# A change to a kernel

A Trainium2 kernel in Tile. Each change is traced through the code before it is run; then its result is given, and at the end why.

## The inputs

From the reference program:

~~~python
D_MODEL = 1024
BATCH = 1
SEQ = 1024
DEPTH = 2
GRID_W = 64
CTX_LEN = 256
HEAD_DIM = 64
D_CONV = 512
CONV_K = 31
NA_HEADS = 8
NA_MAX_ROWS = 8
NA_COLS = 16
WA_HEADS = 8
WA_KV_HEADS = 2
WA_WINDOW = 128
WA_BLOCK = 128
ROPE_BASE = 10000.0
EPS = 1e-6
D_NA = NA_HEADS * HEAD_DIM
D_WA = WA_HEADS * HEAD_DIM
D_WA_KV = WA_KV_HEADS * HEAD_DIM
SPLIT_SIZES = (2 * D_CONV, D_CONV, D_NA, D_NA, D_NA, D_NA, D_WA, D_WA_KV, D_WA_KV, D_WA, 3 * D_MODEL)
D_IN = sum(SPLIT_SIZES)
SPLIT_POINTS = tuple(int(v) for v in np.cumsum(SPLIT_SIZES)[:-1])
SPLIT_STARTS = (0,) + SPLIT_POINTS
kernel_name = 'hybrid_conv_natten_swa_prefix_dit_block'
_drawn_inputs = setup_inputs
def setup_inputs(seed: int = 0) -> dict:
    key = jax.random.key(seed)
    ks = jax.random.split(key, 24)
    L = DEPTH
    def nrm(k, shape, s):
        return jax.random.normal(k, shape, jnp.float32) * s
    return {
        'x': nrm(ks[0], (BATCH, SEQ, D_MODEL), 1.0),
        'c': nrm(ks[1], (BATCH, D_MODEL), 1.0),
        'ctx': nrm(ks[2], (BATCH, CTX_LEN, D_MODEL), 1.0),
        'c_ctx': nrm(ks[3], (D_MODEL,), 1.0),
        'norm_g': 1.0 + nrm(ks[4], (L, D_MODEL), 0.02),
        'w_ada': nrm(ks[5], (L, D_MODEL, 3 * D_MODEL), 0.5 * D_MODEL ** -0.5),
        'b_ada': nrm(ks[6], (L, 3 * D_MODEL), 0.02),
        'w_in': nrm(ks[7], (L, D_MODEL, D_IN), D_MODEL ** -0.5),
        'conv_w': nrm(ks[8], (L, CONV_K, D_CONV), CONV_K ** -0.5),
        'conv_b': nrm(ks[9], (L, D_CONV), 0.02),
        'cln_g': 1.0 + nrm(ks[10], (L, D_CONV), 0.02),
        'cln_b': nrm(ks[11], (L, D_CONV), 0.02),
        'w_proj_a': nrm(ks[12], (L, D_CONV, D_MODEL), D_CONV ** -0.5),
        'na_q_norm': 1.0 + nrm(ks[13], (L, HEAD_DIM), 0.02),
        'na_k_norm': 1.0 + nrm(ks[14], (L, HEAD_DIM), 0.02),
        'na_rpb': nrm(ks[15], (L, NA_HEADS, 2 * NA_MAX_ROWS - 1, 2 * NA_COLS - 1), 0.1),
        'w_proj_b': nrm(ks[16], (L, D_NA, D_MODEL), D_NA ** -0.5),
        'wa_q_norm': 1.0 + nrm(ks[17], (L, HEAD_DIM), 0.02),
        'wa_k_norm': 1.0 + nrm(ks[18], (L, HEAD_DIM), 0.02),
        'wa_sink': nrm(ks[19], (L, WA_HEADS), 1.0),
        'w_proj_c': nrm(ks[20], (L, D_WA, D_MODEL), D_WA ** -0.5),
        'w_o': nrm(ks[21], (L, D_MODEL, D_MODEL), D_MODEL ** -0.5),
    }
def setup_inputs(seed=0):
    import zlib
    import numpy as np
    out = dict(_drawn_inputs(seed))
    spreads = {}
    factors = {'ctx': 4.247,
     'norm_g': 8.0,
     'b_ada': 5.991,
     'conv_b': 8.0,
     'cln_g': 8.0,
     'cln_b': 8.0,
     'na_q_norm': 8.0,
     'na_k_norm': 8.0,
     'na_rpb': 8.0,
     'wa_q_norm': 8.0,
     'wa_k_norm': 8.0,
     'wa_sink': 8.0}
    for name, (base, spread) in spreads.items():
        noise = np.random.default_rng([zlib.crc32(name.encode()), seed]).standard_normal(out[name].shape)
        drawn = base * np.exp(spread * noise) if base else spread * noise
        out[name] = jnp.asarray(drawn.astype(out[name].dtype))
    for name, factor in factors.items():
        out[name] = (out[name] * factor).astype(out[name].dtype)
    return out
~~~

## The kernel

This version passes the check below. Parts that the changes do not touch are left out, as marked.

~~~python
from contextlib import ExitStack
import numpy as np
import concourse.bass as bass
import concourse.tile as tile
from concourse import mybir
from concourse._compat import with_exitstack
F32 = mybir.dt.float32
F32R = mybir.dt.float32r
I32 = mybir.dt.int32
AF = mybir.ActivationFunctionType
ALU = mybir.AluOpType
AX = mybir.AxisListType
PSUM = bass.MemoryType.PSUM
DRAM = bass.MemoryType.DRAM
L = 2
D = 1024
S = 1024
NC = 256
T = S + NC
EPS = 1e-6
NEG = -3.0e38
FILL_NS = 2150.0
KC = 8
UW = 384
UC = 320
TAPS = 31
CPAD = 15
COL0 = (0, 8, 24, 32)
GROUPS = ((0, 512), (512, 512), (1024, 256))
# ... lines 30 to 39 left out
):
# ... lines 41 to 43 left out
    const = ctx.enter_context(tc.tile_pool(name="const", bufs=1))
    hpool = ctx.enter_context(tc.tile_pool(name="hpool", bufs=1))
    ps_mm = ctx.enter_context(tc.tile_pool(name="ps_mm", bufs=2, space=PSUM))
    ps_s = ctx.enter_context(tc.tile_pool(name="ps_s", bufs=1, space=PSUM))
    ps_t = ctx.enter_context(tc.tile_pool(name="ps_t", bufs=1, space=PSUM))
    ps_pv = ctx.enter_context(tc.tile_pool(name="ps_pv", bufs=1, space=PSUM))
    ps_tr = ctx.enter_context(tc.tile_pool(name="ps_tr", bufs=1, space=PSUM))
    dram = ctx.enter_context(tc.tile_pool(name="dram", bufs=1, space=DRAM))
    ident = const.tile([128, 128], F32, name="ident")
    nc.sync.dma_start(out=ident, in_=ident_in)
    ones = const.tile([128, 128], F32, name="ones")
    nc.vector.memset(ones, 1.0)
    mask_t = const.tile([128, 896], F32, name="mask_t")
    nc.sync.dma_start(out=mask_t, in_=wa_mask)
    c_t = const.tile([128, KC, 2], F32, name="c_t")
    nc.sync.dma_start(out=c_t, in_=cc)
    sc_t = const.tile([128, KC, 2], F32, name="sc_t")
    nc.scalar.activation(sc_t, c_t, AF.Tanh, scale=0.5)
    nc.vector.tensor_scalar(sc_t, sc_t, 0.5, 0.5, ALU.mult, ALU.add)
    nc.vector.tensor_tensor(sc_t, sc_t, c_t, ALU.mult)
    x1_d = dram.tile([KC, 128, T], F32, name="x1_d")
    glu_d = dram.tile([4, 128, T], F32, name="glu_d")
    cv_d = dram.tile([4, 128, T], F32, name="cv_d")
    act_d = {br: dram.tile([4, 128, T], F32, name=f"act_{br}_d") for br in "abc"}
    v_d = [[dram.tile([T, 256 if u < 4 else 128], F32, name=f"v_d{l}{u}") for u in range(6)] for l in range(L)]
    qk_d = [[dram.tile([T, 256 if u < 4 else UC], F32, name=f"qk_d{l}{u}") for u in range(6)] for l in range(L)]
    def dump(name, ap):
        if dbg is not None and name in dbg:
            nc.sync.dma_start(out=dbg[name], in_=ap)
    def rsqrt(pool, v, y, tagp):
        shape = list(v.shape)
        a = pool.tile(shape, F32, tag=tagp + "_a", name=tagp + "_a")
        nc.vector.tensor_scalar(a.bitcast(I32), v.bitcast(I32), 1, None, ALU.logical_shift_right)
        nc.vector.tensor_scalar(y.bitcast(I32), a.bitcast(I32), -1, 0x5F3759DF - (1 << 31), ALU.mult, ALU.add)
        for _ in range(3):
            nc.vector.tensor_tensor(a, y, y, ALU.mult)
            nc.vector.scalar_tensor_tensor(a, a, 0.5, v, ALU.mult, ALU.mult)
            nc.vector.scalar_tensor_tensor(y, a, 1.5, y, ALU.subtract, ALU.mult)
    mods = []
    for l in range(L):
        m = const.tile([128, 24, 2], F32, name=f"mod{l}")
        mods.append(m)
# ... lines 86 to 92 stand in the diff
        ld("conv_w", conv_w[l], [128, 4, TAPS])
        ld("conv_b", conv_b[l], [128, 4])
# ... lines 95 to 101 stand in the diff
        n = nj * 128
        ps = ps_tr.tile([128, 512], F32, tag="tr", name="ada_ps")
        src = w_ada[l].rearrange("(k p) n -> p k n", p=128)
        for k0 in range(0, KC, 4):
            w = pool.tile([128, 4, n], F32, tag=tag, bufs=bufs, name="w_ada_t")
            nc.sync.dma_start(out=w, in_=src[:, k0:k0 + 4, j0 * 128:j0 * 128 + n])
            for k in range(4):
                nc.tensor.matmul(
                    ps[0:2, 0:n], lhsT=sc_t[:, k0 + k, :], rhs=w[:, k, :], start=(k0 + k == 0), stop=(k0 + k == KC - 1)
# ... lines 111 to 116 stand in the diff
        nc.vector.tensor_tensor(
            mods[l][:, j0:j0 + nj, :],
            pt[:, 0:2 * nj].rearrange("p (j c) -> p j c", c=2),
            lc["b_ada"][:, j0:j0 + nj, None].to_broadcast([128, nj, 2]),
            ALU.add,
        )
    def gain_cols(l, lc):
        g = const.tile([128, KC, 2], F32, tag="gcol", name=f"gcol{l}")
        nc.vector.scalar_tensor_tensor(
            g, mods[l][:, 8:16, :], 1.0, lc["norm_g"][:, :, None].to_broadcast([128, KC, 2]), ALU.add, ALU.mult
        )
        return g
    def split_tiles(gi):
        n = GROUPS[gi][1]
# ... lines 131 to 133 left out
    def build_h(l, gi, xt, g, pool):
        n = GROUPS[gi][1]
        ci = 1 if gi == 2 else 0
        ps = ps_tr.tile([128, 512], F32, tag="tr", name="ss_ps")
        for k in range(KC):
            sq = pool.tile([128, n], F32, tag="t", bufs=3, name="sq")
            nc.scalar.activation(sq, xt[:, k, :], AF.Square)
            nc.tensor.matmul(ps[:, 0:n], lhsT=ones, rhs=sq, start=(k == 0), stop=(k == KC - 1))
        v = pool.tile([128, n], F32, tag="t", bufs=3, name="var")
        nc.vector.tensor_scalar(v, ps[:, 0:n], 1.0 / D, EPS, ALU.mult, ALU.add)
        r = pool.tile([128, n], F32, tag="t", bufs=3, name="rstd")
        rsqrt(pool, v, r, "t")
        hh, hl = split_tiles(gi)
        for k in range(KC):
            nc.vector.tensor_tensor(xt[:, k, :], xt[:, k, :], r, ALU.mult)
            nc.gpsimd.tensor_scalar(
                xt[:, k, :], xt[:, k, :], g[:, k, ci:ci + 1], mods[l][:, k, ci:ci + 1], ALU.mult, ALU.add
            )
            nc.scalar.activation(hh[:, k, :], xt[:, k, :], AF.Copy)
            nc.vector.tensor_tensor(hl[:, k, :], xt[:, k, :], f32(hh[:, k, :]), ALU.subtract)
        return hh, hl
    def unit_weights(l, u, pa):
        ws = []
        for k in range(KC):
            raw = pa.tile([128, UW], F32, tag="ru", bufs=3, name="ru")
            nc.sync.dma_start(out=raw, in_=wU[l, u, :, k, :])
            w = pa.tile([128, 2, UW], F32R, tag="wu", bufs=8, name="wu")
            nc.scalar.activation(w[:, 0, :], raw, AF.Copy)
# ... lines 162 to 167 stand in the diff
        nqk = 64 * nh
        ws = unit_weights(l, u, pa)
        ss = st["pool"].tile([128, 10, 5], F32, tag="ss", bufs=3, name="ss")
        rstd = st["pool"].tile([128, 10, 5], F32, tag="rstd", bufs=4, name="rstd")
        if l > 0:
            nc.vector.memset(ss[:, 8:10, :], 1.0)
        for t in range(10):
# ... lines 175 to 177 left out
            ps = ps_mm.tile([128, 512], F32, tag="mm", name="u_ps")
            c0 = 0 if full else (128 if na else 256)
            for k in range(KC):
                for i, (a, b) in enumerate(((hh, 0), (hh, 1), (hl, 0))):
                    nc.tensor.matmul(
                        ps[:, c0:UW], lhsT=a[:, k, off * 128:(off + 1) * 128], rhs=ws[k][:, b, c0:UW],
                        start=(k == 0 and i == 0), stop=(k == KC - 1 and i == 2),
                    )
                if k < KC - 1:
                    yield 3 * max((UW - c0) / 2.4, 107)
            h0 = c0 // 64
            sq = pa.tile([128, UC], F32, tag="sq", bufs=1, name="usq")
            nc.scalar.activation(sq[:, c0:nqk], ps[:, c0:nqk], AF.Square)
            nc.vector.tensor_reduce(
                ss[:, t, h0:nh], sq[:, c0:nqk].rearrange("p (h d) -> p h d", d=64), AX.X, ALU.add
# ... lines 193 to 198 stand in the diff
            pv = ps[:, nqk:UW].rearrange("p (a d) -> p a d", d=64)
            nc.scalar.activation(vt[:, 0:nv, 0, :], pv, AF.Copy)
            nc.vector.tensor_tensor(vt[:, 0:nv, 1, :], pv, f32(vt[:, 0:nv, 0, :]), ALU.subtract)
            nc.sync.dma_start(
                out=v_d[l][u][t * 128:(t + 1) * 128, :],
                in_=f32(vt[:, 0:nv]).rearrange("p a b d -> p (a b d)"),
            )
            yield 3 * max((UW - c0) / 2.4, 107)
        var = st["pool"].tile([128, 10, 5], F32, tag="var", bufs=1, name="var")
        nc.vector.tensor_scalar(var[:, :, 0:nh], ss[:, :, 0:nh], 1.0 / 64, EPS, ALU.mult, ALU.add)
        rsqrt(st["pool"], var[:, :, 0:nh], rstd[:, :, 0:nh], "nwt")
        st[u] = rstd
    def transposed(src, col, gi):
        t0, nt = ((0, 4), (4, 4), (8, 2))[gi]
        ps = ps_tr.tile([128, 512], F32, tag="tr", name="t_ps")
        for j in range(nt):
            nc.tensor.transpose(ps[:, j * 128:(j + 1) * 128], src[:, t0 + j, col:col + 128], ident)
        return ps
    def build_q(l, src, col, half, na, pb, res):
        qt = pb.tile([128, T], F32R, tag="qst", bufs=2, name="qst")
        res.append(qt)
        for gi in range(3 if l == 0 else 2):
            o, n = GROUPS[gi]
            ps = transposed(src, col, gi)[64 * half:64 * half + 64, 0:n]
            hi, lo = qt[0:64, o:o + n], qt[64:128, o:o + n]
            if na and gi < 2:
                ps = ps.rearrange("p (r b c) -> p r b c", r=8, b=4)
                hi = hi.rearrange("p (b r c) -> p r b c", b=4, r=8)
                lo = lo.rearrange("p (b r c) -> p r b c", b=4, r=8)
            nc.scalar.activation(hi, ps, AF.Copy)
            nc.vector.tensor_tensor(lo, ps, f32(hi), ALU.subtract)
            yield
    def build_k(src, col, scale, pb, res):
        kh = pb.tile([128, T], F32R, tag="kh", bufs=2, name="kh")
        kl = pb.tile([128, T], F32R, tag="kl", bufs=2, name="kl")
        res.append((kh, kl))
        for gi in range(3):
            o, n = GROUPS[gi]
            ps = transposed(src, col, gi)
# ... lines 238 to 245 left out
    def na_build(l, head, st, lc, pb, hs):
        u, hd = head // 2, head % 2
        rstd = st[u]
        nqt = 10 if l == 0 else 8
        src = qk_d[l][u].rearrange("(t p) c -> p t c", p=128)
        ld = pb.tile([128, 10, 128], F32, tag="ld", bufs=1, name="ld")
        nc.sync.dma_start(out=ld[:, 0:nqt, 0:64], in_=src[:, 0:nqt, hd * 64:hd * 64 + 64])
        nc.sync.dma_start(out=ld[:, :, 64:128], in_=src[:, :, 128 + hd * 64:128 + hd * 64 + 64])
        nm = pb.tile([128, 10, 192], F32, tag="nm", bufs=1, name="nrm")
        nc.gpsimd.tensor_tensor(
            nm[:, 0:nqt, 0:64], ld[:, 0:nqt, 0:64], rstd[:, 0:nqt, hd:hd + 1].to_broadcast([128, nqt, 64]), ALU.mult
        )
        if nqt < 10:
            nc.gpsimd.memset(nm[:, nqt:10, 0:64], 0.0)
        nc.gpsimd.tensor_tensor(
            nm[:, :, 64:128], ld[:, :, 64:128], rstd[:, :, 2 + hd:3 + hd].to_broadcast([128, 10, 64]), ALU.mult
        )
        nc.gpsimd.tensor_scalar(nm[:, :, 128:192], nm[:, :, 64:128], 1.0, 1.0, ALU.mult, ALU.mult)
        vc = pb.tile([128, 2, 128], F32R, tag="vc", bufs=2, name="vc")
        vsrc = v_d[l][u][:, hd * 128:hd * 128 + 128]
        nc.sync.dma_start(out=f32(vc), in_=vsrc[S:T, :].rearrange("(t p) c -> p t c", p=128))
        yield
        res = []
        yield from build_k(nm, 64, lc["kg"], pb, res)
        yield from build_q(l, nm, 0, 0, True, pb, res)
        hs.update(kk=res[0], qt=res[1], vc=vc, vsrc=vsrc)
    def na_tiles(l, head, lc, pb, hs, bias_t):
        u, hd = head // 2, head % 2
        kk, qt, vc, vsrc = hs["kk"], hs["qt"], hs["vc"], hs["vsrc"]
        dst = act_d["b"][u][64 * hd:64 * hd + 64]
        for b in range(4):
            vp = pb.tile([128, 4, 128], F32R, tag="vp", bufs=2, name="vp")
            v4 = vsrc[0:S, :].rearrange("(r c) e -> r c e", c=64)
            for rg in range(4):
                nc.sync.dma_start(out=f32(vp[:, rg, :]), in_=v4[rg * 4:rg * 4 + 4, COL0[b]:COL0[b] + 32, :])
            pair = [None, dst[:, 0:S].rearrange("p (g x) -> p g x", g=2)[:, :, b * 128:(b + 1) * 128]]
            for g in range(2):
                def win(kt, g=g, b=b):
                    return kt[:, 0:S].rearrange("p (r c) -> p r c", c=64)[:, 4 * g:4 * g + 12, COL0[b]:COL0[b] + 32]
                vl = [vp[:, g + c, :] for c in range(3)] + [vc[:, c, :] for c in range(2)]
                bt = bias_t[g]
                nc.sync.dma_start(out=bt[:, 0:384], in_=na_bias[l, head, g * 4 + b])
                nc.gpsimd.tensor_scalar(bt[:, 0:384], bt[:, 0:384], -1.0, 1.0, ALU.mult, ALU.mult)
                yield Tile(qt, g * 512 + b * 128, kk, win, 384, bt, None, vl, pair, g, pb)
        if l == 0:
            pair = [None, dst[:, S:T].rearrange("p (g x) -> p g x", g=2)]
# ... lines 292 to 315 stand in the diff
        rstd = st[u]
        nqt = 10 if l == 0 else 8
        src = qk_d[l][u].rearrange("(t p) c -> p t c", p=128)
        if j == 0:
            ld = pb.tile([128, 10, 128], F32, tag="ld", bufs=1, name="ld")
            nc.sync.dma_start(out=ld[:, :, 0:64], in_=src[:, :, 256:320])
# ... lines 322 to 328 stand in the diff
            yield from build_k(nm, 0, -0.125, pb, res)
            st["kk"] = res[0]
            wv = pb.tile([128, 10, 128], F32R, tag="wv", bufs=1, name="wv")
            nc.sync.dma_start(out=f32(wv), in_=v_d[l][u].rearrange("(t p) c -> p t c", p=128))
            st["wv"] = wv
        if j % 2 == 0:
            ld = pb.tile([128, 10, 128], F32, tag="ld", bufs=1, name="ld")
            nc.sync.dma_start(out=ld[:, 0:nqt, :], in_=src[:, 0:nqt, j * 64:j * 64 + 128])
            nm = pb.tile([128, 10, 192], F32, tag="nm", bufs=1, name="nrm")
            v = nm[:, :, 0:128].rearrange("p t (h d) -> p t h d", d=64)
            lv = ld.rearrange("p t (h d) -> p t h d", d=64)
            for i in range(2):
                nc.gpsimd.tensor_tensor(
# ... lines 342 to 348 stand in the diff
        yield from build_q(l, st["nm"], 0, j % 2, False, pb, res)
        hs.update(kk=st["kk"], wv=st["wv"], qt=res[0])
    def wa_tiles(l, head, lc, pb, hs):
        kk, wv, qt = hs["kk"], hs["wv"], hs["qt"]
        dst = act_d["c"][head // 2][64 * (head % 2):64 * (head % 2) + 64]
        sink = lc["sink"][:, head:head + 1]
        for n2 in range(5 if l == 0 else 4):
            pair = [None, dst[:, n2 * 256:(n2 + 1) * 256].rearrange("p (g x) -> p g x", g=2)]
            for i in range(2):
# ... lines 358 to 371 left out
                yield Tile(
                    qt, n * 128, kk, win, w, bias, sink, [wv[:, c, :] for c in chunks], pair, i, pb, ctx_first=(n == 7)
                )
    class Tile:
        def __init__(self, qt, q0, kk, win, w, bias, sink, vlist, pair, idx, pb, ctx_first=False):
            self.qt, self.q0, self.kk, self.win, self.w, self.bias, self.sink = qt, q0, kk, win, w, bias, sink
# ... lines 378 to 380 left out
        def scores(self):
# ... lines 382 to 385 left out
            cx = 512 if not self.ctx_first else 0
            wo = 512 - w if not self.ctx_first else 256
            if w:
                for i, kt in enumerate(self.kk):
                    nc.tensor.matmul(sp[:, wo:wo + w], lhsT=q, rhs=self.win(kt), start=(i == 0), stop=(i == 1))
            for i, kt in enumerate(self.kk):
                nc.tensor.matmul(sp[:, cx:cx + 256], lhsT=q, rhs=kt[:, S:T], start=(i == 0), stop=(i == 1))
# ... lines 393 to 399 stand in the diff
                scalar=-NEG if self.sink is None else self.sink, op0=ALU.add, op1=ALU.min, accum_out=nm,
            )
            if self.sink is not None:
                n += 1
            self.den = pb.tile([128, 1], F32, tag="den", bufs=4, name="den")
            nc.scalar.activation(
                self.p[:, 0:n], self.p[:, 0:n], AF.Exp, bias=nm, scale=-1.0, accum_out=self.den
# ... lines 407 to 412 left out
        def turn(self):
# ... lines 414 to 420 left out
            nc.vector.tensor_tensor(self.pt[:, 0:nch, 1, :], tv, f32(self.pt[:, 0:nch, 0, :]), ALU.subtract)
        def values(self):
            if self.idx == 0:
                self.pair[0] = new_pv()
            pv = self.pair[0][:, self.idx].rearrange("p b c -> p (b c)")
            for c in range(self.nch):
                nc.tensor.matmul(
                    pv, lhsT=self.vlist[c], rhs=self.pt[:, c].rearrange("p i q -> p (i q)"),
# ... lines 429 to 432 left out
    def combine(pv, dst, pb):
        a = pb.tile([128, 2, 128], F32, tag="cb_a", bufs=1, name="cb_a")
        nc.scalar.activation(a, pv[:, :, 1, :], AF.Copy)
        b = pb.tile([128, 2, 128], F32, tag="cb_b", bufs=1, name="cb_b")
        nc.vector.tensor_tensor(b, pv[:, :, 0, :], a, ALU.add)
# ... lines 438 to 443 left out
        t = ps_pv.tile([128, 512], F32, tag="pv", name="pv")
# ... lines 445 to 447 left out
        raw = pw.tile([128, 4, 128], F32, tag="rf", bufs=3, name="rf")
        nc.sync.dma_start(out=raw[:, 0:n, :], in_=src)
        w = pw.tile([128, 4, 2, 128], F32R, tag="wf", bufs=4, name="wf")
# ... lines 451 to 455 left out
    def run(gen):
        for _ in gen:
            pass
    class Fill:
# ... lines 460 to 462 left out
        def add(self, name, gen):
            self.items.append((name, gen))
        def pull(self, ns):
            self.debt += ns
            while self.debt > 0 and self.items:
                self.step()
            if not self.items:
                self.debt = 0.0
# ... lines 471 to 475 left out
        def finish(self, name):
            while any(n == name for n, _ in self.items):
                self.step()
            self.debt = 0.0
    def product(w, hx, n, ps):
        hh, hl = hx
        kn = 4 * len(w)
        for k in range(kn):
            wt = w[k // 4]
            for i, (b, a) in enumerate(((0, hh), (0, hl), (1, hh))):
                nc.tensor.matmul(
                    ps[:, 0:n], lhsT=wt[:, k % 4, b, :], rhs=a[:, k, 0:n],
                    start=(k == 0 and i == 0), stop=(k == kn - 1 and i == 2),
                )
            if k < kn - 1:
                yield 3 * max(n / 2.4, 107)
# ... lines 492 to 499 left out
    def glu(l, c, h, pw, ngr):
        wv_ = load_block(wF[l, c], pw)
        wg_ = load_block(wF[l, 4 + c], pw)
        for gi in range(ngr):
            o, n = GROUPS[gi]
            pg = mm_tile("glu_g")
            yield from product(wg_, h[gi], n, pg)
            pvv = mm_tile("glu_v")
            yield from product(wv_, h[gi], n, pvv)
            t = pw.tile([128, 512], F32, tag="t", bufs=3, name="glu_t")
            nc.scalar.activation(t[:, 0:n], pg[:, 0:n], AF.Tanh, scale=0.5)
            nc.vector.scalar_tensor_tensor(t[:, 0:n], t[:, 0:n], 1.0, pvv[:, 0:n], ALU.add, ALU.mult)
# ... lines 512 to 571 stand in the diff
        half = 0.25 if br == "a" else 0.5
        og = []
        for gi in range(ngr):
            n = GROUPS[gi][1]
            og.append((
                py.tile([128, 4, n], F32R, tag=f"ogh{gi}", name=f"ogh{gi}"),
                py.tile([128, 4, n], F32R, tag=f"ogl{gi}", name=f"ogl{gi}"),
            ))
        for c in range(4):
            w = load_block(wF[l, i0 + c], pw)
            for gi in range(ngr):
                o, n = GROUPS[gi]
                ov = px.tile([128, 544], F32, tag="cv", bufs=2, name="ov")
                nc.sync.dma_start(out=ov[:, 0:n], in_=act_d[br][c][:, o:o + n])
                ps = mm_tile("gt_ps")
                run(product(w, h[gi], n, ps))
                t = pw.tile([128, 512], F32, tag="t", bufs=3, name="gt_t")
                nc.scalar.activation(t[:, 0:n], ps[:, 0:n], AF.Tanh, scale=0.5)
                nc.vector.scalar_tensor_tensor(t[:, 0:n], t[:, 0:n], 1.0, ps[:, 0:n], ALU.add, ALU.mult)
                a0, a1 = t[:, 0:n], ov[:, 0:n]
                if br == "b" and gi < 2:
                    a0 = a0.rearrange("p (r b c) -> p r b c", r=8, b=4)
                    a1 = a1.rearrange("p (b r c) -> p r b c", b=4, r=8)
                nc.gpsimd.tensor_tensor(a0, a0, a1, ALU.mult)
                nc.scalar.activation(og[gi][0][:, c, :], t[:, 0:n], AF.Copy, scale=half)
# ... lines 597 to 602 stand in the diff
            for gi in range(ngr):
                n = GROUPS[gi][1]
                pg = mm_tile("mg_ps")
                run(product(wg, h[gi], n, pg))
                pp = s_tile("pp_ps")
                run(product(wp, og[gi], n, pp))
                t = pw.tile([128, 512], F32, tag="t", bufs=3, name="mg_t")
                nc.scalar.activation(t[:, 0:n], pg[:, 0:n], AF.Tanh, scale=0.5)
                if first:
                    nc.vector.scalar_tensor_tensor(y[gi][:, f, :], t[:, 0:n], 1.0, pp[:, 0:n], ALU.add, ALU.mult)
# ... lines 613 to 618 stand in the diff
            for gi in gis:
                o, n = GROUPS[gi]
                ci = 1 if gi == 2 else 0
                xr = px.tile([128, 544], F32, tag="cv", bufs=2, name="xr")
                nc.sync.dma_start(out=xr[:, 0:n], in_=xsrc[f][:, o:o + n])
                ps = mm_tile("wo_ps")
                run(product(w, ysp[gi], n, ps))
                nc.vector.scalar_tensor_tensor(
                    y[gi][:, f, :], ps[:, 0:n], mods[l][:, 16 + f, ci:ci + 1], xr[:, 0:n], ALU.mult, ALU.add
                )
                dst = out if l == L - 1 else x1_d
                nc.sync.dma_start(out=dst[f][:, o:o + n], in_=y[gi][:, f, :])
    def sched():
        return tc.manual_schedule(engines={mybir.EngineType.PE})
    def attention(l, st, lc, pb, fill):
# ... lines 634 to 641 stand in the diff
            if i in need:
                fill.finish(f"u{need[i]}")
            if i < 8:
                return na_build(l, i, st, lc, pb, info[i])
            return wa_build(l, i - 8, st, lc, pb, info[i])
        run(build(0))
        last = []
        for i in range(16):
            nxt = None
# ... lines 651 to 668 stand in the diff
        last[-1].turn()
        last[-2].values()
        last[-1].values()
    lc = load_layer_consts(0)
    pa = None
    h = {}
    def k_gain(lc):
        nc.vector.tensor_scalar(lc["sink"], lc["sink"], -1.0, None, ALU.mult)
        lc["kg"] = const.tile([128, 1], F32, tag="lc_kg", name="kg")
# ... lines 678 to 680 left out
    for l in range(L):
        ngr = 3 if l == 0 else 2
        with ExitStack() as sw:
            pools = {}
            def left(nm):
                return tc.tile_pool(name=f"{nm}{l}", bufs=1, reuse_waits="tile", side="left")
            def right(nm):
                return tc.tile_pool(name=f"{nm}{l}", bufs=1, reuse_waits="tile", side="right")
            spa = ExitStack()
            pa = spa.enter_context(left("pa"))
            if l == 0:
                with right("st") as st:
                    xs = {}
                    for gi in range(3):
                        o, n = GROUPS[gi]
# ... lines 696 to 702 stand in the diff
                        h[gi] = build_h(0, gi, xs[gi], g, st)
            def glu_all():
                spa.close()
                pools["pw"] = sw.enter_context(left("pw"))
# ... lines 707 to 713 stand in the diff
                    fill.add(f"u{u}", project_unit(l, u, h, lc, pa, state))
                fill.add("glu", glu_all())
                attention(l, state, lc, pb, fill)
                fill.finish("glu")
            pw = pools["pw"]
            px = sw.enter_context(left("px"))
# ... lines 720 to 738 stand in the diff
                ysp[gi] = split_tiles(gi)
                for k in range(KC):
                    nc.scalar.activation(ysp[gi][0][:, k, :], y[gi][:, k, :], AF.Copy, scale=0.5)
                    nc.vector.scalar_tensor_tensor(
                        ysp[gi][1][:, k, :], y[gi][:, k, :], 0.5, f32(ysp[gi][0][:, k, :]), ALU.mult, ALU.subtract
                    )
            xsrc = xT if l == 0 else x1_d
            output_pass(l, (0,), y, ysp, pw, px, lc, xsrc)
            if l + 1 < L:
                lc = lc_next
                g = gain_cols(l + 1, lc)
                k_gain(lc)
                h[0] = build_h(l + 1, 0, y[0], g, pw)
            output_pass(l, (1, 2)[:ngr - 1], y, ysp, pw, px, lc, xsrc)
            if l + 1 < L:
                for gi in (1, 2):
                    h[gi] = build_h(l + 1, gi, y[gi], g, pw)
        if stop == f"l{l}":
            return
_ORDER = [
    "xT", "cc", "w_ada", "b_ada", "norm_g", "wU", "wF", "wP", "wO", "conv_w", "conv_b", "cln_g", "cln_b",
    "na_gain", "wa_gain", "na_bias", "wa_sink", "wa_mask", "rope", "ident_in",
]
def _layout(inp):
    f = np.float32
    a = {k: np.asarray(v) for k, v in inp.items()}
    r = {}
    xt = np.concatenate([a["x"][0], a["ctx"][0]], axis=0).T
    r["xT"] = xt.reshape(KC, 128, T)
    r["cc"] = np.stack([a["c"][0].reshape(KC, 128).T, a["c_ctx"].reshape(KC, 128).T], axis=-1)
    r["w_ada"] = a["w_ada"]
    cols = lambda v, n: v.reshape(L, n, 128).transpose(0, 2, 1)
# ... lines 771 to 774 left out
    for u in range(4):
        us.append(np.concatenate([w[:, :, b + u * 128:b + (u + 1) * 128] for b in (1536, 2048, 2560)], axis=-1))
    for g in range(2):
        us.append(np.concatenate([
            w[:, :, 3584 + g * 256:3584 + (g + 1) * 256], w[:, :, 4096 + g * 64:4096 + (g + 1) * 64],
            w[:, :, 4224 + g * 64:4224 + (g + 1) * 64]], axis=-1))
    r["wU"] = np.stack(us, axis=1).reshape(L, 6, KC, 128, UW).transpose(0, 1, 3, 2, 4)
    starts = [0, 512, 1024, 3072, 4352] + [4864 + 512 * i for i in range(6)]
    blocks = np.concatenate([w[:, :, s:s + 512] for s in starts], axis=-1)
    r["wF"] = blocks.reshape(L, KC, 128, 44, 128).transpose(0, 3, 2, 1, 4)
    r["wP"] = np.stack([a["w_proj_a"], a["w_proj_b"], a["w_proj_c"]], axis=1).reshape(
        L, 3, 4, 128, KC, 128).transpose(0, 1, 4, 3, 2, 5)
    r["wO"] = a["w_o"].reshape(L, KC, 128, KC, 128).transpose(0, 3, 2, 1, 4)
    r["conv_w"] = a["conv_w"].reshape(L, TAPS, 4, 128).transpose(0, 3, 2, 1)
    for n in ("conv_b", "cln_g", "cln_b"):
# ... lines 790 to 796 stand in the diff
    r["wa_mask"] = np.zeros((128, 896), f)
    r["wa_mask"][:, 256:640] = np.where(np.abs(s[None, :] - 128 - q[:, None]) <= 128, 0.0, -NEG)
    padded = np.concatenate([a["na_rpb"].reshape(L, 8, 15 * 31), np.full((L, 8, 1), NEG, f)], axis=-1)
    idx = np.full((8, 128, 384), 15 * 31, np.int64)
    for g in range(2):
        for b in range(4):
            i = 8 * g + q // 16
# ... lines 804 to 806 left out
            rs = np.clip(i - 4, 0, 8)[:, None]
            cs = np.clip(j - 8, 0, 48)[:, None]
            ok = (kr >= rs) & (kr < rs + 8) & (kc >= cs) & (kc < cs + 16)
            at = (kr[None] - i[:, None] + 7) * 31 + kc[None] - j[:, None] + 15
            idx[g * 4 + b] = np.where(ok, at, 15 * 31)
    r["na_bias"] = padded[:, :, idx]
    inv = (f(10000.0) ** (-np.arange(16, dtype=f) / f(16))).astype(f)
    pos = np.concatenate([
        2 * np.arange(8)[:, None] + np.arange(128)[None, :] // 64, np.arange(128)[None, :] % 64]).astype(f)
    ang = pos[:, :, None] * inv
    r["rope"] = np.stack([np.cos(ang), np.sin(ang)], axis=2).astype(f).transpose(1, 0, 2, 3)
    r["ident_in"] = np.eye(128, dtype=f)
    return {k: np.ascontiguousarray(v) for k, v in r.items()}
def kernel(**inputs):
    import concourse.bacc as bacc
    from concourse.bass_utils import run_bass_kernel_spmd
    arrays = _layout(inputs)
    nc = bacc.Bacc("TRN2", target_bir_lowering=False, num_devices=1)
    args = [
        nc.dram_tensor("in_" + n, arrays[n].shape, mybir.dt.from_np(arrays[n].dtype), kind="ExternalInput").ap()
        for n in _ORDER
    ]
    args.append(nc.dram_tensor("out_y", (KC, 128, S), F32, kind="ExternalOutput").ap())
# ... lines 830 to 832 left out
    y = np.asarray(res.results[0]["out_y"]).reshape(D, S)
    return np.ascontiguousarray(y.T)[None]
~~~

## The check

Each version is built for the chip and then run in the instruction-level simulator with its race detector on. The run must end, and the outputs must be finite and agree with the reference within bounds. A version can fail by a data race, a semaphore race, a deadlock, NaN or inf, wrong values, a read of memory that it has not written, or a refusal by the build. The simulator fills memory that was never written with NaN and refuses most reads of bytes that still belong to an earlier tile. Tile gives a tile its slot at its first write; tiles of one tag take their slots in the order in which the code first writes them, while other ready work may be reordered; a deadlock over slots is found when the kernel is built.

## Change 1, to the kernel above

~~~diff
--- before.py
+++ after.py
@@ -86,7 +86,7 @@
     def load_layer_consts(l):
         t = {}
         def ld(nm, src, shape):
-            t[nm] = const.tile(shape, F32, tag="lc_" + nm, name=f"lc_{nm}{l}")
+            t[nm] = const.tile(shape, F32, tag="lc_" + nm, bufs=2, name=f"lc_{nm}{l}")
             nc.sync.dma_start(out=t[nm], in_=src)
         ld("b_ada", b_ada[l], [128, 24])
         ld("norm_g", norm_g[l], [128, KC])
@@ -95,7 +95,6 @@
         ld("cln_g", cln_g[l], [128, 4])
         ld("cln_b", cln_b[l], [128, 4])
         ld("na_gain", na_gain[l], [128, 2])
-        ld("wa_gain", wa_gain[l], [128, 2, 64])
         ld("sink", wa_sink[l], [128, 8])
         return t
     def ada_block(l, lc, pool, j0, nj, tag, bufs):
@@ -111,6 +110,7 @@
                 )
         row = pool.tile([2, n], F32, tag="ada_r", bufs=1, name="ada_row")
         nc.vector.tensor_copy(row, ps[0:2, 0:n])
+        yield
         pt = ps_tr.tile([128, 512], F32, tag="tr", name="ada_pt")
         for j in range(nj):
             nc.tensor.transpose(pt[:, 2 * j:2 * j + 2], row[:, j * 128:(j + 1) * 128], ident[0:2, 0:2])
@@ -162,6 +162,23 @@
             nc.vector.tensor_tensor(w[:, 1, :], raw, f32(w[:, 0, :]), ALU.subtract)
             ws.append(w)
         return ws
+    def wa_rope(v, t, gain, pool, tab):
+        nh = v.shape[1]
+        nc.gpsimd.tensor_tensor(v, v, gain, ALU.mult)
+        if t >= 8:
+            return
+        r1 = pool.tile([128, 160], F32, tag="r1", bufs=1, name="r1")
+        r2 = pool.tile([128, 160], F32, tag="r2", bufs=1, name="r2")
+        vv = v.rearrange("p h (e i f) -> p h e i f", e=2, i=2)
+        a1 = r1.rearrange("p (h i f) -> p h i f", i=2, f=16)
+        a2 = r2.rearrange("p (h i f) -> p h i f", i=2, f=16)
+        bc = [128, nh, 2, 16]
+        for e in range(2):
+            cs, sn = tab[:, 8 if e else t, 0, :], tab[:, 8 if e else t, 1, :]
+            nc.gpsimd.tensor_tensor(a1, vv[:, :, e], cs[:, None, None, :].to_broadcast(bc), ALU.mult)
+            nc.gpsimd.tensor_tensor(a2, vv[:, :, e], sn[:, None, None, :].to_broadcast(bc), ALU.mult)
+            nc.gpsimd.tensor_tensor(vv[:, :, e, 0], a1[:, :, 0], a2[:, :, 1], ALU.subtract)
+            nc.gpsimd.tensor_tensor(vv[:, :, e, 1], a1[:, :, 1], a2[:, :, 0], ALU.add)
     def project_unit(l, u, h, lc, pa, st):
         na = u < 4
         nh = 4 if na else 5
@@ -193,6 +210,9 @@
             )
             stg = pa.tile([128, UC], F32, tag="stg", bufs=2, name="stg")
             nc.scalar.activation(stg[:, c0:nqk], ps[:, c0:nqk], AF.Copy)
+            if not na:
+                h1 = c0 // 64
+                wa_rope(stg[:, c0:nqk].rearrange("p (h d) -> p h d", d=64), t, lc["wa_gain"][:, h1:5, :], pa, st["rope"])
             nc.sync.dma_start(out=qk_d[l][u][t * 128:(t + 1) * 128, c0:nqk], in_=stg[:, c0:nqk])
             vt = pa.tile([128, 2, 2, 64], F32R, tag="vr", bufs=2, name="vr")
             nv = 2 if na else 1
@@ -292,24 +312,6 @@
             for j in range(2):
                 vl = [vc[:, c, :] for c in range(2)]
                 yield Tile(qt, S + j * 128, kk, None, 0, mask_t, None, vl, pair, j, pb)
-    def wa_rope(v, t0, t1, nh, lcg, pb, st_rope):
-        for t in range(t0, t1):
-            vt = v[:, t]
-            nc.gpsimd.tensor_tensor(vt, vt, lcg[:, None, :].to_broadcast([128, nh, 64]), ALU.mult)
-            if t >= 8:
-                continue
-            r1 = pb.tile([128, 128], F32, tag="r1", bufs=1, name="r1")
-            r2 = pb.tile([128, 128], F32, tag="r2", bufs=1, name="r2")
-            vv = vt.rearrange("p h (e i f) -> p h e i f", e=2, i=2)
-            a1 = r1[:, 0:64 * nh].rearrange("p (h e i f) -> p h e i f", e=2, i=2, f=16)
-            a2 = r2[:, 0:64 * nh].rearrange("p (h e i f) -> p h e i f", e=2, i=2, f=16)
-            for e in range(2):
-                cs, sn = st_rope[:, 8 if e else t, 0, :], st_rope[:, 8 if e else t, 1, :]
-                bc = [128, nh, 2, 16]
-                nc.gpsimd.tensor_tensor(a1[:, :, e], vv[:, :, e], cs[:, None, None, :].to_broadcast(bc), ALU.mult)
-                nc.gpsimd.tensor_tensor(a2[:, :, e], vv[:, :, e], sn[:, None, None, :].to_broadcast(bc), ALU.mult)
-            nc.gpsimd.tensor_tensor(vv[:, :, :, 0], a1[:, :, :, 0], a2[:, :, :, 1], ALU.subtract)
-            nc.gpsimd.tensor_tensor(vv[:, :, :, 1], a1[:, :, :, 1], a2[:, :, :, 0], ALU.add)
     def wa_build(l, head, st, lc, pb, hs):
         g, j = head // 4, head % 4
         u = 4 + g
@@ -322,7 +324,6 @@
             nm = pb.tile([128, 10, 192], F32, tag="nm", bufs=1, name="nrm")
             kv = nm[:, :, 0:64]
             nc.gpsimd.tensor_tensor(kv, ld[:, :, 0:64], rstd[:, :, 4:5].to_broadcast([128, 10, 64]), ALU.mult)
-            wa_rope(kv[:, :, None, :], 0, 10, 1, lc["wa_gain"][:, 1, :], pb, st["rope"])
             nc.gpsimd.tensor_scalar(nm[:, :, 64:128], kv, 1.0, 1.0, ALU.mult, ALU.mult)
             yield
             res = []
@@ -342,7 +343,6 @@
                     v[:, 0:nqt, i, :], lv[:, 0:nqt, i, :],
                     rstd[:, 0:nqt, j + i:j + i + 1].to_broadcast([128, nqt, 64]), ALU.mult
                 )
-            wa_rope(v, 0, nqt, 2, lc["wa_gain"][:, 0, :], pb, st["rope"])
             st["nm"] = nm
             yield
         res = []
@@ -393,7 +393,7 @@
             n = w + 256
             self.p = pb.tile([128, 641], F32, tag="p", bufs=3, name="p")
             if self.sink is not None:
-                nc.gpsimd.tensor_scalar(self.p[:, n:n + 1], self.sink, 1.0, 1.0, ALU.mult, ALU.mult)
+                nc.vector.tensor_copy(self.p[:, n:n + 1], self.sink)
             nm = pb.tile([128, 1], F32, tag="nmx", bufs=4, name="nmx")
             nc.vector.tensor_tensor_reduce(
                 out=self.p[:, 0:n], in0=sp[:, o:o + n], in1=self.bias[:, 0:n], scale=1.0,
@@ -512,60 +512,65 @@
             nc.gpsimd.tensor_scalar(t[:, 0:n], t[:, 0:n], 0.5, 1.0, ALU.mult, ALU.mult)
             nc.sync.dma_start(out=glu_d[c][:, o:o + n], in_=t[:, 0:n])
             yield 6 * max(n / 2.4, 107)
-    def conv(l, c, lc, pw, px, ngr):
-        for gi in range(ngr):
-            o, n = GROUPS[gi]
-            lo, hi = (0, S) if gi < 2 else (S, T)
-            a = px.tile([128, 544], F32, tag="cva", bufs=1, name="cv_in")
-            s0, s1 = max(o - CPAD, lo), min(o + n + CPAD, hi)
-            d0 = s0 - (o - CPAD)
-            if d0:
-                nc.gpsimd.memset(a[:, 0:d0], 0.0)
-            if d0 + s1 - s0 < n + 2 * CPAD:
-                nc.gpsimd.memset(a[:, d0 + s1 - s0:n + 2 * CPAD], 0.0)
-            nc.sync.dma_start(out=a[:, d0:d0 + s1 - s0], in_=glu_d[c][:, s0:s1])
-            r = px.tile([128, 544], F32, tag="cvr", bufs=1, name="cv_out")
-            nc.vector.tensor_scalar(
-                r[:, 0:n], a[:, 0:n], lc["conv_w"][:, c, 0:1], lc["conv_b"][:, c:c + 1], ALU.mult, ALU.add
+    def conv(l, gi, c, lc, px):
+        o, n = GROUPS[gi]
+        lo, hi = (0, S) if gi < 2 else (S, T)
+        a = px.tile([128, 544], F32, tag="cva", bufs=1, name="cv_in")
+        s0, s1 = max(o - CPAD, lo), min(o + n + CPAD, hi)
+        d0 = s0 - (o - CPAD)
+        if d0:
+            nc.gpsimd.memset(a[:, 0:d0], 0.0)
+        if d0 + s1 - s0 < n + 2 * CPAD:
+            nc.gpsimd.memset(a[:, d0 + s1 - s0:n + 2 * CPAD], 0.0)
+        nc.sync.dma_start(out=a[:, d0:d0 + s1 - s0], in_=glu_d[c][:, s0:s1])
+        r = px.tile([128, 544], F32, tag="cvr", bufs=1, name="cv_out")
+        nc.vector.tensor_scalar(
+            r[:, 0:n], a[:, 0:n], lc["conv_w"][:, c, 0:1], lc["conv_b"][:, c:c + 1], ALU.mult, ALU.add
+        )
+        for k in range(1, TAPS):
+            nc.vector.scalar_tensor_tensor(
+                r[:, 0:n], a[:, k:k + n], lc["conv_w"][:, c, k:k + 1], r[:, 0:n], ALU.mult, ALU.add
             )
-            for k in range(1, TAPS):
-                nc.vector.scalar_tensor_tensor(
-                    r[:, 0:n], a[:, k:k + n], lc["conv_w"][:, c, k:k + 1], r[:, 0:n], ALU.mult, ALU.add
-                )
-            nc.sync.dma_start(out=cv_d[c][:, o:o + n], in_=r[:, 0:n])
-    def conv_norm(l, lc, pw, px, ngr):
-        for gi in range(ngr):
-            o, n = GROUPS[gi]
-            xs = []
-            ps = ps_tr.tile([128, 512], F32, tag="tr", name="ln_ps")
-            for c in range(4):
-                tg = ("cv", "cv", "cva", "cvr")[c]
-                a = px.tile([128, 544], F32, tag=tg, bufs=2 if c < 2 else 1, name="ln_in")
-                nc.sync.dma_start(out=a[:, 0:n], in_=cv_d[c][:, o:o + n])
-                nc.tensor.matmul(ps[:, 0:n], lhsT=ones, rhs=a[:, 0:n], start=(c == 0), stop=(c == 3))
-                xs.append(a)
-            ps2 = ps_pv.tile([128, 512], F32, tag="pv", name="ln_ps2")
-            for c in range(4):
-                a = xs[c]
-                nc.vector.scalar_tensor_tensor(a[:, 0:n], ps[:, 0:n], -1.0 / 512, a[:, 0:n], ALU.mult, ALU.add)
-                sq = pw.tile([128, 512], F32, tag="t", bufs=3, name="ln_sq")
-                nc.scalar.activation(sq[:, 0:n], a[:, 0:n], AF.Square)
-                nc.tensor.matmul(ps2[:, 0:n], lhsT=ones, rhs=sq[:, 0:n], start=(c == 0), stop=(c == 3))
-            v = pw.tile([128, 512], F32, tag="t", bufs=3, name="ln_v")
-            nc.vector.tensor_scalar(v[:, 0:n], ps2[:, 0:n], 1.0 / 512, EPS, ALU.mult, ALU.add)
-            r = pw.tile([128, 512], F32, tag="t", bufs=3, name="ln_r")
-            rsqrt(px, v[:, 0:n], r[:, 0:n], "t")
-            for c in range(4):
-                a = xs[c]
-                nc.gpsimd.tensor_tensor(a[:, 0:n], a[:, 0:n], r[:, 0:n], ALU.mult)
-                nc.gpsimd.tensor_scalar(
-                    a[:, 0:n], a[:, 0:n], lc["cln_g"][:, c:c + 1], lc["cln_b"][:, c:c + 1], ALU.mult, ALU.add
-                )
-                t = pw.tile([128, 512], F32, tag="t", bufs=3, name="ln_t")
-                nc.scalar.activation(t[:, 0:n], a[:, 0:n], AF.Tanh, scale=0.5)
-                nc.vector.scalar_tensor_tensor(a[:, 0:n], t[:, 0:n], 1.0, a[:, 0:n], ALU.add, ALU.mult)
-                nc.sync.dma_start(out=act_d["a"][c][:, o:o + n], in_=a[:, 0:n])
-    def branch(l, br, h, pw, px, py, y, first, ngr):
+            if k % 8 == 0:
+                yield
+        nc.sync.dma_start(out=cv_d[c][:, o:o + n], in_=r[:, 0:n])
+    def conv_norm(l, gi, lc, pw, px):
+        o, n = GROUPS[gi]
+        xs = []
+        ps = ps_tr.tile([128, 512], F32, tag="tr", name="ln_ps")
+        for c in range(4):
+            tg = ("cv", "cv", "cva", "cvr")[c]
+            a = px.tile([128, 544], F32, tag=tg, bufs=2 if c < 2 else 1, name="ln_in")
+            nc.sync.dma_start(out=a[:, 0:n], in_=cv_d[c][:, o:o + n])
+            xs.append(a)
+        yield
+        for c in range(4):
+            nc.tensor.matmul(ps[:, 0:n], lhsT=ones, rhs=xs[c][:, 0:n], start=(c == 0), stop=(c == 3))
+        yield
+        ps2 = ps_pv.tile([128, 512], F32, tag="pv", name="ln_ps2")
+        sqs = []
+        for c in range(4):
+            a = xs[c]
+            nc.vector.scalar_tensor_tensor(a[:, 0:n], ps[:, 0:n], -1.0 / 512, a[:, 0:n], ALU.mult, ALU.add)
+            sq = pw.tile([128, 512], F32, tag="t", bufs=3, name="ln_sq")
+            nc.scalar.activation(sq[:, 0:n], a[:, 0:n], AF.Square)
+            nc.tensor.matmul(ps2[:, 0:n], lhsT=ones, rhs=sq[:, 0:n], start=(c == 0), stop=(c == 3))
+            yield
+        v = pw.tile([128, 512], F32, tag="t", bufs=3, name="ln_v")
+        nc.vector.tensor_scalar(v[:, 0:n], ps2[:, 0:n], 1.0 / 512, EPS, ALU.mult, ALU.add)
+        r = pw.tile([128, 512], F32, tag="t", bufs=3, name="ln_r")
+        rsqrt(px, v[:, 0:n], r[:, 0:n], "t")
+        for c in range(4):
+            a = xs[c]
+            nc.gpsimd.tensor_tensor(a[:, 0:n], a[:, 0:n], r[:, 0:n], ALU.mult)
+            nc.gpsimd.tensor_scalar(
+                a[:, 0:n], a[:, 0:n], lc["cln_g"][:, c:c + 1], lc["cln_b"][:, c:c + 1], ALU.mult, ALU.add
+            )
+            t = px.tile([128, 512], F32, tag="t_a", bufs=1, name="ln_t")
+            nc.scalar.activation(t[:, 0:n], a[:, 0:n], AF.Tanh, scale=0.5)
+            nc.vector.scalar_tensor_tensor(a[:, 0:n], t[:, 0:n], 1.0, a[:, 0:n], ALU.add, ALU.mult)
+            nc.sync.dma_start(out=act_d["a"][c][:, o:o + n], in_=a[:, 0:n])
+    def branch(l, br, h, pw, px, py, y, first, ngr, side, stage):
         i0 = {"a": 8, "b": 12, "c": 16}[br]
         j0 = {"a": 20, "b": 28, "c": 36}[br]
         pi = "abc".index(br)
@@ -597,6 +602,8 @@
                 nc.vector.scalar_tensor_tensor(
                     og[gi][1][:, c, :], t[:, 0:n], half, f32(og[gi][0][:, c, :]), ALU.mult, ALU.subtract
                 )
+                next(side, None)
+        stage["products"] = True
         for f in range(KC):
             wg = load_block(wF[l, j0 + f], pw)
             wp = [load_w(wP[l, pi, f], pw)]
@@ -613,6 +620,7 @@
                 else:
                     nc.vector.scalar_tensor_tensor(t[:, 0:n], t[:, 0:n], 1.0, pp[:, 0:n], ALU.add, ALU.mult)
                     nc.gpsimd.tensor_tensor(y[gi][:, f, :], y[gi][:, f, :], t[:, 0:n], ALU.add)
+                next(side, None)
     def output_pass(l, gis, y, ysp, pw, px, lc, xsrc):
         for f in range(KC):
             w = load_block(wO[l, f], pw)
@@ -634,8 +642,6 @@
         need = {0: 0, 2: 1, 4: 2, 6: 3, 8: 4, 12: 5}
         info = [{} for _ in range(16)]
         bias_t = [pb.tile([128, 640], F32, name=f"bias{i}") for i in range(2)]
-        st["rope"] = pb.tile([128, 9, 2, 16], F32, name="rope_t")
-        nc.sync.dma_start(out=st["rope"], in_=rope)
         for bt in bias_t:
             nc.gpsimd.memset(bt[:, 384:640], 0.0)
         def build(i):
@@ -651,18 +657,19 @@
             tiles = na_tiles(l, i, lc, pb, info[i], bias_t) if i < 8 else wa_tiles(l, i - 8, lc, pb, info[i])
             for n, tile_ in enumerate(tiles):
                 tile_.scores()
+                f = FILL_NS * (0.6 if tile_.w == 0 else 1.0)
+                fill.pull(f * 0.5)
                 if len(last) > 1:
                     last[-2].values()
-                f = FILL_NS * (0.6 if tile_.w == 0 else 1.0)
-                fill.pull(f * 0.4)
                 if last:
                     last[-1].turn()
                 tile_.weights()
-                if n == 1 and i < 15:
+                if n == 0 and i < 15:
                     nxt = build(i + 1)
-                if nxt is not None and n > 0:
+                    next(nxt)
+                if nxt is not None and n > 1:
                     next(nxt, None)
-                fill.pull(f * 0.6)
+                fill.pull(f * 0.5)
                 last = last[-1:] + [tile_]
             if nxt is not None:
                 run(nxt)
@@ -696,7 +703,7 @@
                         xs[gi] = st.tile([128, KC, n], F32, name=f"x{gi}")
                         nc.sync.dma_start(out=xs[gi], in_=xT[:, :, o:o + n].rearrange("k p t -> p k t"))
                     for j in range(0, 16, 2):
-                        ada_block(0, lc, st, j, 2, "ada", 5)
+                        run(ada_block(0, lc, st, j, 2, "ada", 5))
                     g = gain_cols(0, lc)
                     k_gain(lc)
                     for gi in range(3):
@@ -707,7 +714,10 @@
                 for c in range(4):
                     yield from glu(l, c, h, pools["pw"], ngr)
             with right("pb") as pb, sched():
-                state = {"pool": pb}
+                state = {"pool": pb, "rope": pb.tile([128, 9, 2, 16], F32, name="rope_t")}
+                nc.sync.dma_start(out=state["rope"], in_=rope)
+                lc["wa_gain"] = pb.tile([128, 5, 64], F32, name="wa_gain_t")
+                nc.sync.dma_start(out=lc["wa_gain"], in_=wa_gain[l])
                 fill = Fill()
                 run(project_unit(l, 0, h, lc, pa, state))
                 for u in range(1, 6):
@@ -720,19 +730,30 @@
             py = sw.enter_context(right("py"))
             sw.enter_context(sched())
             y = {gi: py.tile([128, KC, GROUPS[gi][1]], F32, name=f"y{gi}") for gi in range(ngr)}
-            branch(l, "b", h, pw, px, py, y, True, ngr)
-            branch(l, "c", h, pw, px, py, y, False, ngr)
-            for c in range(4):
-                conv(l, c, lc, pw, px, ngr)
-            conv_norm(l, lc, pw, px, ngr)
-            for j in range(16, 24):
-                ada_block(l, lc, pw, j, 1, "rf", 3)
-            branch(l, "a", h, pw, px, py, y, False, ngr)
-            lc_next = None
-            if l + 1 < L:
-                lc_next = load_layer_consts(l + 1)
-                for j in range(16):
-                    ada_block(l + 1, lc_next, pw, j, 1, "rf", 3)
+            stage = {"products": False}
+            def side_work():
+                for gi in range(ngr):
+                    for c in range(4):
+                        yield from conv(l, gi, c, lc, px)
+                while not stage["products"]:
+                    yield
+                for gi in range(ngr):
+                    yield from conv_norm(l, gi, lc, pw, px)
+            def side_ada():
+                for j in range(16, 24):
+                    yield from ada_block(l, lc, pw, j, 1, "rf", 3)
+                    yield
+                if l + 1 < L:
+                    for j in range(16):
+                        yield from ada_block(l + 1, lc_next, pw, j, 1, "rf", 3)
+                        yield
+            lc_next = load_layer_consts(l + 1) if l + 1 < L else None
+            side, ada = side_work(), side_ada()
+            branch(l, "b", h, pw, px, py, y, True, ngr, side, {})
+            branch(l, "c", h, pw, px, py, y, False, ngr, side, stage)
+            run(side)
+            branch(l, "a", h, pw, px, py, y, False, ngr, ada, {})
+            run(ada)
             ysp = {}
             for gi in range(ngr):
                 n = GROUPS[gi][1]
@@ -790,7 +811,7 @@
         r[n] = cols(a[n], 4)
     r["na_gain"] = np.stack([np.concatenate([a[n]] * 2, axis=-1) for n in ("na_q_norm", "na_k_norm")], axis=-1)
     r["wa_gain"] = np.broadcast_to(
-        np.stack([a["wa_q_norm"], a["wa_k_norm"]], axis=1)[:, None], (L, 128, 2, 64))
+        np.stack([a["wa_q_norm"]] * 4 + [a["wa_k_norm"]], axis=1)[:, None], (L, 128, 5, 64))
     r["wa_sink"] = np.broadcast_to(a["wa_sink"][:, None, :], (L, 128, 8))
     q = np.arange(128)
     s = np.arange(384)
~~~

### Trace

1. Hunks in order.
 - `load_layer_consts`: `lc_*` tags in `const` get `bufs=2`; `wa_gain` leaves it.
 - `ada_block`: becomes a generator, with one `yield` between `row` and `pt` (both PSUM tiles are tag `tr`).
 - `wa_rope`: rewritten per token tile, with r1/r2 `[128,160]` in `pa`.
 - `project_unit`: applies it to `stg` before the store to `qk_d`.
 - `wa_build`: both rope calls go.
 - `weights`: the sink copy moves from GpSimd to Vector.
 - `conv`, `conv_norm`: generators per group; `ln_t` takes tag `t_a` in `px`.
 - `branch`: `next(side, None)` in both loops, and `stage["products"]`.
 - `attention`: the rope load leaves; fill moves ahead of `values`; the build starts at n == 0.
 - Main: `run(ada_block)`; rope and gain tiles in `pb`; side generators; an early `lc_next`.
 - Layout: `wa_gain` becomes (L,128,5,64).

2. Do gain and rope still give the same numbers when done before the rstd multiply? rstd is one scalar per token and head, and both gain and rotation are linear, so they commute with it. The sum of squares comes from `ps` through `sq`, not from `stg`, so it stays free of the gain. Rotation: output 0 is `a1[:, :, 0]` minus `a2[:, :, 1]`, that is x0·cos − x1·sin; output 1 is x1·cos + x0·sin, as in the removed code. Both products are taken before either half is overwritten. Same.

3. Shapes. With c0 = 0 and nqk = 320, v is [128,5,64]. r1 holds 160 = 5·2·16, so a1 is [128,5,2,16], matching `vv[:, :, e]` and bc. With c0 = 256, v is [128,1,64] and the gain slice `[:, 4:5, :]` matches, but a1 would still have 5 heads. Does that reach the products? The line setting `full` is left out. `ss[:, 8:10, :]` is preset only for l > 0, and nqt = 8 there needs q for all t < 8, so narrow tiles are t = 8 and 9, which leave at `if t >= 8: return`. Gain head order is four q, then k, as the layout stacks it and as `src[:, :, 256:320]` reads k. Correct.

4. Operands in `wa_rope` are all SBUF tiles on GpSimd (`stg`, r1, r2, rope, gain), so the PSUM ban in the Trainium skill is not met. `stg` is written by ACT, changed by GpSimd, read by DMA; these are tile dependencies. `state["rope"]` and `lc["wa_gain"]` are loaded before the first `project_unit`, under the names read. `lc` is the same dictionary for all units, and layer 1 fills its own new one.

5. Sink: Vector copies one fp32 SBUF column into `p[:, n:n+1]`, then the reduce writes `p[:, 0:n]`. The bytes are disjoint; the Exp reads n+1 columns after both.

6. The early build. At n = 0 of head i, `na_build(i+1)` writes `vc` (bufs=2). Heads i−1 and i hold the two slots. The last tile of head i−1 reads its `vc` in `values`, which is written in the code only at n = 1 of head i. So the new `vc` DMA stands ahead of the release it waits for. Does that close a cycle? PE is held in written order. Between the DMA and that `values` PE has fill products and scores of head i. None reads the new `vc`; build(i+1) resumes only at `n > 1`, where its transposes of `nm` begin, and these do not read `vc` either. Other ready DMAs may pass the waiting one. The chain ends at the older `values`, which needs only its own `pt`, the old `vc` and `vp`. No cycle.

7. WA heads at n = 0. Odd j goes straight to `build_q`, allocating `qst` (bufs=2). The third-last user, head i−1, reads `qst` only in scores, all already written. Even j rewrites `ld` and `nm`, whose readers ended with `run(nxt)`. `wv` for head 12 waits for head 11's last `values`, reached at n = 1 of head 12, while the first `values` needing the new `wv` comes at n = 2. `next(nxt)` cannot raise, since both builders yield.

8. Fill before `values`: the projection uses the `mm` bank and `pa` tags; it touches neither `pv` nor `pt`. `values` of the older tile still precedes `turn` of the newer one, so the `pt` order stands.

9. Side work, layer 0. Branch b calls next 12 + 24 = 36 times; 12 convs yield 3 times each (k = 8, 16, 24), 36 yields. Then `while not stage["products"]` holds `conv_norm` until branch c has left its first loop. Why it matters: `conv_norm` holds both `cv` slots across yields, and `ov` in the first loop uses `cv`. After the flag only `conv_norm` takes `cv` until `run(side)` ends it; branch a comes after. b and a pass a throwaway `{}`, so b cannot raise the flag early.

10. Tag `t` (3 slots), shared by `mg_t` and `ln_sq`: each sq is consumed by its matmul before the yield. v and r come after the last yield and finish in one step. `ln_t` now waits in `t_a` for rsqrt's scratch, which has ended. `cva` and `cvr` pass in order from the last conv to the norm.

11. PSUM: `ln_ps` (tr) and `ln_ps2` (pv) stay open over yields while branch c runs `mm_tile` and `s_tile`. The bodies of those two are left out; the printed `new_pv` and `tr` users do not occur in the branch. The accumulation groups therefore have their own banks as far as printed lines show. In `ada_block`, `ps` is read out by `tensor_copy` before the yield, so `pt` can take `tr`; nothing else in branch a does. `ada_r` has one slot, and one block is open at a time.

12. Constants: `lc_next` is loaded while `lc` is still read, which two slots allow. `lc_kg` and `gcol` keep one slot and are rewritten after attention. `mods` 16–23 and layer 1's 0–15 are complete at `run(ada)`, before `output_pass` and `gain_cols`. `lc_next` is bound before the generator first runs.

13. Space, branch phase, bytes per partition: h 81920; y 40960; og 40960; pw 6144 + 16384 + 6144 + 512 = 29184; px 8704 + 2048 = 10752; sum 203776. const: 512 + 512 + 3584 + 128 + 384 = 5120, lc about 1600, kg and gcol about 100. That is about 210600 of the about 208 KiB the Trainium skill calls usable. It fits, assuming `split_tiles` shares its tags. Attention phase: `pa` grows 1280, `pb` by 1280 − 1024 = 256, const a few hundred. That total cannot be formed, as `pt` and the `combine` tiles are left out; it is the remaining doubt.

14. Weighing: arithmetic, shapes, names and tag orders close. The riskiest new access is the early `vc` write of step 6, closed because no PE work written before the releasing `values` reads the new `vc`. The unseen space in step 13 could still make the build refuse. The forecast is that the version passes.

Verdict before the run: it passes the check (chance of passing: 77 in 100).

### Result

The version passed the check.

## Why change 1 passed

A near version deadlocked:

~~~text
DeadlockException: Deadlock detected!
Tile ov_11808 (needed by I-11809, InstDMACopy from kernel.py::590) is waiting for a slot of tag 'cv' of pool 'px0' (bufs=2); all of that tag's slots are held by ln_in_11800, ln_in_11802.
Tile ln_in_12091 (needed by I-12092, InstDMACopy from kernel.py::544) is waiting for a slot of tag 'cva' of pool 'px0' (bufs=1); all of that tag's slots are held by ln_in_11804.
Tile ln_in_12093 (needed by I-12094, InstDMACopy from kernel.py::544) is waiting for a slot of tag 'cvr' of pool 'px0' (bufs=1); all of that tag's slots are held by ln_in_11806.
[cut]
~~~

From that version to this one:

~~~diff
--- before.py
+++ after.py
@@ -571,5 +571,5 @@
             nc.vector.scalar_tensor_tensor(a[:, 0:n], t[:, 0:n], 1.0, a[:, 0:n], ALU.add, ALU.mult)
             nc.sync.dma_start(out=act_d["a"][c][:, o:o + n], in_=a[:, 0:n])
-    def branch(l, br, h, pw, px, py, y, first, ngr, side):
+    def branch(l, br, h, pw, px, py, y, first, ngr, side, stage):
         i0 = {"a": 8, "b": 12, "c": 16}[br]
         j0 = {"a": 20, "b": 28, "c": 36}[br]
@@ -604,4 +604,5 @@
                 )
                 next(side, None)
+        stage["products"] = True
         for f in range(KC):
             wg = load_block(wF[l, j0 + f], pw)
@@ -730,8 +731,11 @@
             sw.enter_context(sched())
             y = {gi: py.tile([128, KC, GROUPS[gi][1]], F32, name=f"y{gi}") for gi in range(ngr)}
+            stage = {"products": False}
             def side_work():
                 for gi in range(ngr):
                     for c in range(4):
                         yield from conv(l, gi, c, lc, px)
+                while not stage["products"]:
+                    yield
                 for gi in range(ngr):
                     yield from conv_norm(l, gi, lc, pw, px)
@@ -746,8 +750,8 @@
             lc_next = load_layer_consts(l + 1) if l + 1 < L else None
             side, ada = side_work(), side_ada()
-            branch(l, "b", h, pw, px, py, y, True, ngr, side)
-            branch(l, "c", h, pw, px, py, y, False, ngr, side)
+            branch(l, "b", h, pw, px, py, y, True, ngr, side, {})
+            branch(l, "c", h, pw, px, py, y, False, ngr, side, stage)
             run(side)
-            branch(l, "a", h, pw, px, py, y, False, ngr, ada)
+            branch(l, "a", h, pw, px, py, y, False, ngr, ada, {})
             run(ada)
             ysp = {}
~~~

The weakest place is tag `cv` in `px` (2 slots). `conv_norm` writes `ln_in` for c = 0 and 1 into it and keeps both across yields, until its last act stores. `ov`, in the first loop of `branch`, uses the same tag.

In layer 0 each of 12 convs yields 3 times (k = 8, 16, 24), 36 in all, and branch b calls `next` 12 + 24 = 36 times. The first call in branch c therefore finishes the last conv. Without the flag it would enter `conv_norm`, which takes both slots. The next `ov` needs a slot whose release lies in side steps written later. The message names `ov_11808` waiting on `ln_in_11800` and `ln_in_11802`, directly after the four `ln_in` tiles.

A likely path back, which the cut message does not name, is tag `t`: `gt_t` tiles wait for `ov` and fill the 3 slots that `ln_sq` needs.

The edit adds `while not stage["products"]: yield`, sets the flag after c's first loop, and gives b a throwaway `{}`. All of c's `ov` tiles then precede `ln_in`. `run(side)` ends the norm before branch a allocates `ov`. The deciding rule is the slot order of a tag, from the check and the message.

On a chip. No chip run of this version is shown, and a pass in the simulator leaves that open.

The trace in hindsight. The forecast was right. Step 9 decided it: the count of 36 and 36, the two `cv` slots held across yields, and the flag that keeps `conv_norm` out until the `ov` loop is done.

Step 13 is false at "6144 + 16384 + 6144 + 512 = 29184": `build_h` with `pw` calls `rsqrt(pool, v, r, "t")`, which adds a `t_a` tile of 2048 there. `pw` is 31232 and the sum 205824, so the total is about 212650, close under the about 212,800 usable.

Step 1 is false at "`weights`: the sink copy moves": the printed lines run on from `def scores(self):` to that copy with no other `def` between, so it stands in `scores`. Step 13 also calls the `combine` tiles left out, though `cb_a` and `cb_b` are printed. Neither slip touches the forecast.

Step 3 rested on the left-out `full`, step 11 on `mm_tile` and `s_tile`, step 13 on `split_tiles`. The pass settles the space doubt for the build, in both phases.

To carry over. When a generator is interleaved with a loop, list the slots it holds across each yield and check whether the loop allocates from the same tag; count the `next` calls to find where the generator stands when that loop begins.
